# A change to a kernel

A Trainium2 kernel in raw Bass. Each change is traced through the code before it is run; then its result is given, and at the end why.

## The inputs

From the reference program:

~~~python
D_MODEL = 1024
BATCH = 1
SEQ = 256
DEPTH = 1
N_META = 16
GDN_HEADS = 8
GDN_DK = 128
GDN_DV = 128
CONV_WIDTH = 4
CHUNK = 64
ATT_HEADS = 8
ATT_KV_HEADS = 2
ATT_HD = 128
ATT_GROUP = ATT_HEADS // ATT_KV_HEADS
IDX_HEADS = 8
IDX_HD = 64
TOPK_MAX = 256
Q_BLOCK = 128
ROPE_THETA = 10000.0
D_FF = 4 * D_MODEL
EPS = 1e-6
GDN_QK_W = GDN_HEADS * GDN_DK
GDN_V_W = GDN_HEADS * GDN_DV
ATT_Q_W = ATT_HEADS * ATT_HD
ATT_KV_W = ATT_KV_HEADS * ATT_HD
SPLITS = (GDN_QK_W, GDN_QK_W, GDN_V_W, GDN_V_W, GDN_HEADS, GDN_HEADS,
          ATT_Q_W, ATT_KV_W, ATT_KV_W, IDX_HEADS * IDX_HD, IDX_HD, IDX_HEADS,
          D_MODEL, D_MODEL)
N_IN = sum(SPLITS)
DEPTH_2 = 2
N_A_LAYERS = DEPTH_2 // 2
N_B_LAYERS = DEPTH_2 - N_A_LAYERS
RET_HEADS = 4
RET_QK_DIM = D_MODEL // RET_HEADS
RET_V_DIM = 2 * RET_QK_DIM
RET_CHUNK = 128
DIFF_HEAD_DIM = 64
DIFF_HEADS = D_MODEL // (2 * DIFF_HEAD_DIM)
D_FF_2 = ((8 * D_MODEL // 3 + 127) // 128) * 128
CONV_WIDTH_2 = 3
ROPE_BASE = 10000.0
def setup_inputs(seed=0):
    out = dict(first_inputs(seed))
    for name, value in second_inputs(seed + 1).items():
        if name != "x":
            out[name + "_2"] = value
    return out
def setup_inputs(seed=0):
    import zlib
    import numpy as np
    out = dict(_drawn_inputs(seed))
    spreads = {}
    factors = {'post_mlp_norm': 2.693,
     'a_norm_post_2': 4.49,
     'kv_norm_2': 5.011,
     'b_norm_pre_2': 7.735,
     'b_norm_post_2': 63.671,
     'b_subln_2': 58.531,
     'ffn_norm_pre_2': 2.99,
     'ffn_norm_post_2': 4.402,
     'ffn_conv_b_2': 3.004}
    for name, (base, spread) in spreads.items():
        noise = np.random.default_rng([zlib.crc32(name.encode()), seed]).standard_normal(out[name].shape)
        drawn = base * np.exp(spread * noise) if base else spread * noise
        out[name] = __import__('jax').numpy.asarray(drawn.astype(out[name].dtype))
    for name, factor in factors.items():
        out[name] = (out[name] * factor).astype(out[name].dtype)
    return out
~~~

## The kernel

This version passes the check below. Parts that the changes do not touch are left out, as marked.

~~~python
import math
from contextlib import ExitStack
import numpy as np
import concourse.bass as bass
from concourse import mybir
F32 = mybir.dt.float32
F32R = mybir.dt.float32r
ALU = mybir.AluOpType
ACT = mybir.ActivationFunctionType
AX = mybir.AxisListType
P = 128
D = 1024
# ... lines 13 to 28 left out
STREAM = [("small", 1), ("qkv", 12), ("iq", 2), ("av", 1), ("ak", 1), ("aq", 4), ("gb", 4), ("z", 4),
          ("ga", 4), ("wbd", 4), ("wbg", 4), ("wout", 4), ("up", 16), ("down", 16), ("rq", 4), ("rk", 4),
          ("rv", 8), ("rg", 8), ("ro", 8), ("fu0", 22), ("fd0", 12), ("dk", 4), ("dq", 4), ("dv", 4),
          ("do", 4), ("fu1", 22), ("fd1", 12)]
FIRST = {}
# ... lines 34 to 78 left out
class Chain:
    def __init__(self, eng, sem):
        self.eng, self.sem, self.n = eng, sem, 0
    def link(self, ins):
        ins.then_inc(self.sem, 1)
        self.n = self.n + 1
        self.eng.wait_ge(self.sem, self.n)
def slots(eng, name, step, body=4, chain=None, links=0, lead=0):
    first, count = FIRST[name], dict(STREAM)[name]
    for j in range(lead):
        step(first + j, 0, j)
    loops = (count - lead) // body if count - lead >= 2 * body else 0
    if loops:
        before = chain.n if chain else 0
# ... lines 93 to 99 left out
    for j in range(lead + loops * body, count):
        step(first + j, 0, j)
def program(nc, stream, params, const1, const2, x_in, x_tok, gains, y_out):
    ctx = ExitStack()
    with ctx:
# ... lines 105 to 120 left out
        ones = nxt("ones", [P, P])
# ... lines 122 to 135 left out
        top8 = nxt("top8", [P, 8])
# ... lines 137 to 174 left out
        yt = at("yt", B + 101376, [P, 2, D])
        junk = at("junk", B + 92672, [P, D])
        gp = at("gp", B + 96768, [P, D])
# ... lines 178 to 250 left out
        PS = [ctx.enter_context(nc.psum_tensor(f"lin{n}", [P, 2, 512], F32)) for n in range(2)]
        AUX = [ctx.enter_context(nc.psum_tensor(f"aux{n}", [P, 512], F32)) for n in range(4)]
        def sem(name):
            return ctx.enter_context(nc.semaphore(name))
# ... lines 255 to 257 left out
        slot_done = sem("slot_done")
        pair_free = [sem(f"pair_free{n}") for n in range(2)]
# ... lines 260 to 270 left out
        dve_own = sem("dve_own")
        pool_own = sem("pool_own")
        named = {}
        def S(name):
            if name not in named:
                named[name] = sem(name)
            return named[name]
# ... lines 278 to 283 left out
        def use_loop(count, banks_names):
# ... lines 285 to 290 left out
            for n in range(4):
                filled[n] += per[n] * count
# ... lines 293 to 305 left out
        def pcol(name, n=0, count=1):
            return par[:, PCOL[name] + n:PCOL[name] + n + count]
        def pdyn(name, n, count=1):
            return par[:, bass.ds(PCOL[name] + n, count)]
# ... lines 310 to 351 left out
        for bank, name in ((0, "vt0_0"), (1, "kt0_0"), (2, "vt1_0"), (3, "kt1_0"), (0, "vt1_1"), (1, "kt1_1"),
                           (2, "gb0_0"), (3, "gb1_0"), (0, "gb1_1"), (1, "kk0_0"), (2, "kk1_0"), (3, "qk1_0"),
                           (0, "kk1_1"), (1, "qk1_1")):
            use(bank, name)
        for bank, a, g in FIRST_X[1]:
# ... lines 357 to 363 left out
        for bank, name in ((2, "r1_0"), (0, "gb2_0"), (1, "gb2_1"), (3, "r1_1")):
            use(bank, name)
        use_level("last1")
        for bank, name in ((2, "kk2_0"), (3, "qk2_0"), (0, "v1_0"), (1, "v1_1"), (2, "kk2_1"), (3, "qk2_1"),
                           (0, "vt2_0"), (1, "vt2_1"), (2, "o1_0"), (3, "s1_0"), (2, "o1_1"), (3, "s1_1")):
            use(bank, name)
        for bank, a, g in FIRST_X[2]:
# ... lines 371 to 375 left out
        for bank, name in ((0, "v2_0"), (1, "v2_1"), (2, "o2_0"), (3, "o2_1")):
# ... lines 377 to 386 left out
        for hh in range(4):
            use(hh, f"rs{hh}")
        for hh in range(5):
# ... lines 390 to 395 left out
        use_turn("diff")
# ... lines 397 to 409 left out
        def load_hi(s0, it):
# ... lines 411 to 413 left out
            if s0 >= RAW_N:
                nc.scalar.wait_ge(slot_done, s0 - RAW_N + 1 + 4 * it)
            nc.scalar.copy(whi[:, s0 % 4], raw[:, s0 % 4]).then_inc(hi_ready, 1)
        def load_lo(s0, it):
            if s0 >= NSLOT:
                return
            nc.vector.wait_ge(hi_ready, s0 + 1 + 4 * it)
            nc.vector.tensor_tensor(wlo[:, s0 % 4], raw[:, s0 % 4], whi[:, s0 % 4].bitcast(F32),
                                    ALU.subtract).then_inc(lo_ready, 1)
        def slot_in(s0, it):
            nc.tensor.wait_ge(lo_ready, s0 + 1 + 4 * it)
        def pair_in(u0, it, per):
            if u0 >= 2:
                nc.tensor.wait_ge(pair_free[u0 % 2], u0 // 2 + it * per)
# ... lines 428 to 436 left out
        def feature_slot(s0, pair, hi, lo, ready=None, pace=2):
            T = hi.shape[-1]
            step = pace if ready else KT
            for k1 in range(0, KT, step):
                if ready:
                    nc.tensor.wait_ge(S(ready), k1 // step + 1)
                for t in range(2):
                    for kt in range(k1, k1 + step):
                        ins = mm3(PS[pair][:, t, 0:T], s0, kt, slice(t * P, t * P + P), hi[:, kt], lo[:, kt], kt == 0,
# ... lines 446 to 452 left out
        POST = {"wout": "postmix", "down": "postmlp", "ro": "postret", "do": "postdiff", "fd0": "postffn0",
                "fd1": "postffn1"}
        PRE_GAIN = {"mlp": "pre_mlp", "ret": "a_pre", "ffn0": "f_pre0", "diff": "kv", "ffn1": "f_pre1"}
        LAYER_OF = {"mlp": "up", "ret": "rq", "ffn0": "fu0", "diff": "dk", "ffn1": "fu1"}
        GROUP = {"wout": 2, "down": 8, "ro": 4, "do": 2, "fd0": 6, "fd1": 6}
        pair_first = {}
        n = 0
        for name, count in STREAM:
            pair_first[name] = n
            n += count // GROUP.get(name, 1)
        def pe_layer(name, hi, lo, body=4, lead=0, ready=None, pace=2, pre=None):
            def step(s0, it, j):
# ... lines 465 to 467 left out
                feature_slot(s0, u0 % 2, hi, lo, ready=ready if j == 0 else None, pace=pace).then_inc(slot_done, 1)
# ... lines 469 to 473 left out
        def pe_post_layer(pe, name, hi, lo, ready, kts, count):
            tag, group = POST[name], GROUP[name]
            for j in range(dict(STREAM)[name]):
                s, g, half = FIRST[name] + j, j % group, j // group
                u = pair_first[name] + half
# ... lines 479 to 482 left out
                pe.wait_ge(S(ready), count(end))
                wh, wl = quarters(whi, s), quarters(wlo, s)
                for c in range(2):
                    for kt in range(4 * g, end):
                        xh, xl = (a[:, kt, c * P:c * P + P] for a in (hi, lo))
                        for n, (a, b) in enumerate(((xh, wh), (xh, wl), (xl, wh))):
                            ins = nc.tensor.matmul(PS[u % 2][:, c], a, b[:, kt - 4 * g], start=kt == 0 and n == 0,
                                                   stop=kt == kts - 1 and n == 2)
                    if c == 0 and g == group - 1:
                        ins.then_inc(S("tile_" + tag), 1)
                ins.then_inc(slot_done, 1)
# ... lines 494 to 513 left out
        def keep_warm(layer, n, slot=0):
            u = pair_first[layer] + slot
            pair_in(u, 0, 0)
            for _ in range(n):
                nc.tensor.matmul(PS[u % 2][:, 0, 0:P], ones[:], ones[:], start=True, stop=True)
# ... lines 519 to 522 left out
        def after(eng, name, it=0):
            bank, n, per = USE[name]
            eng.wait_ge(aux_free[bank], n + it * per)
        def pair_done(eng, u):
            eng.wait_ge(pair_free[u % 2], u // 2 + 1)
# ... lines 528 to 531 left out
        def _(sp):
# ... lines 533 to 544 left out
            with sp.Fori(1, NSLOT // 4) as it:
                for r in range(4):
                    sp.wait_ge(slot_done, it * 4 + (r - 3))
                    slot = stream[bass.ds(it * 4 + r, 1)].rearrange("o p k n -> (o p) k n")
                    sp.dma_start(raw[:, r], slot).then_inc(w_loaded[r], 16)
            for s in range(NSLOT // 4 * 4, NSLOT):
                sp.wait_ge(slot_done, s - 3)
# ... lines 552 to 565 left out
        def pool_gain(pool, name):
            n = list(POST).index(name)
            pool.dma_start(gp[:], gains[n]).then_inc(S("gain_" + POST[name]), 16)
# ... lines 569 to 603 left out
        def act_pre(act, own, pre):
# ... lines 605 to 611 left out
            for c in range(2):
                ins = nc.scalar.activation(yt[:, c], ht[:, c], ACT.Square, accum_out=s2[:, c:c + 1])
            own.link(ins)
            nc.scalar.activation(rcol[:], s2[:], ACT.Sqrt, scale=1.0 / D, bias=eps[:, 0:1]).then_inc(S("root_" + pre), 1)
            load_hi(FIRST[LAYER_OF[pre]] + 2, 0)
            if pre == "diff":
# ... lines 618 to 628 left out
        def act_layer_out(act, own, name, pre=None):
            tag, group, count = POST[name], GROUP[name], dict(STREAM)[name]
            nc.scalar.activation(gtmp[:, 2, 0, 1:2], eps[:, 0:1], ACT.Sqrt)
            for j in range(count):
                s, half = FIRST[name] + j, j // group
                u = pair_first[name] + half
                if j % group == group - 1:
                    for c in range(2):
                        if c:
                            act.wait_ge(slot_done, s + 1)
                        else:
                            act.wait_ge(S("tile_" + tag), half + 1)
                        n = 2 * half + c
                        nc.scalar.activation(junk[:, c * 512:c * 512 + 512], PS[u % 2][:, c], ACT.Square, accum_out=ss[:, n:n + 1])\
                            .then_inc(S("ss_" + tag), 1)
                        if half:
                            act.wait_ge(S("ss_" + tag), n + 1)
                            nc.scalar.activation(rc[:, c:c + 1], ss[:, n:n + 1], ACT.Sqrt, scale=1.0 / D,
                                                 bias=bs[:, c:c + 1]).then_inc(S("root_" + tag), 1)
                    if half == 0:
                        act.wait_ge(S("ss_" + tag), 2)
                        own.link(nc.scalar.activation(bs[:], ss[:, 0:2], ACT.Identity, scale=1.0 / D, bias=eps[:, 0:1]))
                if j < count - 1:
# ... lines 652 to 654 left out
        def act_body(act, own):
# ... lines 656 to 668 left out
            act.wait_ge(slot_done, 1)
            nc.scalar.copy(ik[:], PS[0][:, 0, 0:T1])
            nc.scalar.copy(smf[0:24], PS[0][0:24, 1, 0:T1]).then_inc(pair_free[0], 1)
            load_hi(3, 0)
            act.wait_ge(par_in, 16)
            def conv(s0, it, j):
# ... lines 675 to 677 left out
                act.wait_ge(slot_done, s0 + 1 + 4 * it)
                for t in range(2):
                    col = (2 * j + t) * 4 + 3 + it * 32
                    ins = nc.scalar.activation(ctmp[:, u0 % 2, t], PS[u0 % 2][:, t, 0:T1], ACT.Copy,
# ... lines 682 to 684 left out
                act.wait_ge(pair_free[u0 % 2], u0 // 2 + 1 + 2 * it)
# ... lines 686 to 696 left out
            def up(s0, it, j):
                u0 = pair_first["up"] + j
                load_hi(s0 + 3, it)
                act.wait_ge(pair_free[u0 % 2], u0 // 2 + 1 + 2 * it)
# ... lines 701 to 707 left out
        def act_attend(act, own):
# ... lines 709 to 714 left out
            def decay():
# ... lines 716 to 719 left out
                own.link(nc.scalar.activation(gtmp[:, 1], gtmp[:, 0], ACT.Abs))
                own.link(nc.scalar.activation(gtmp[:, 1], gtmp[:, 1], ACT.Exp, scale=-1.0))
                nc.scalar.activation(gtmp[:, 1], gtmp[:, 1], ACT.Ln, bias=ones[:, 0:1]).then_inc(S("g_ln"), 1)
            def project_out(name, j):
                s, u = FIRST[name] + j, pair_first[name] + j
                act.wait_ge(slot_done, s + 1)
                if name == "av":
                    nc.scalar.copy(av[:, 0:2], PS[u % 2][:, :, 0:NCOL])
                    nc.scalar.copy(av[0:META, 2], PS[u % 2][0:META, 0, NCOL:2 * NCOL]).then_inc(pair_free[u % 2], 1)
                elif name == "ak":
                    nc.scalar.copy(ak[:], PS[u % 2][:, :, 0:T1]).then_inc(pair_free[u % 2], 1)
                else:
                    dst = iq if name == "iq" else aq
                    nc.scalar.copy(dst[:, 2 * j:2 * j + 2], PS[u % 2][:, :, META:T1]).then_inc(pair_free[u % 2], 1)
                load_hi(s + 3, 0)
            def relus(t, half):
                W = META + P + t * P
                for hh in range(4 * half, 4 * half + 4):
                    b = full(act, f"idx{t}_{hh}")
                    n = t * H1 + hh
                    if n >= 4:
                        act.wait_ge(S("relu_used"), n - 3)
                    is_free(nc.scalar.activation(irelu[:, hh % 4, 0:W], b[:, 0:W], ACT.Relu), f"idx{t}_{hh}")
            for step in PROJECT:
                if step[0] == "idx":
                    relus(step[1], step[2])
                elif step[0] == "l2":
                    b = full(act, "l2sum")
                    is_free(nc.scalar.copy(rhead[0:16, 0:T1], b[0:16, 0:T1]), "l2sum")
                elif step[0] == "cum":
                    act.wait_ge(S("bcg"), 1)
                    own.link(nc.scalar.activation(kroot, knorm, ACT.Sqrt))
                elif step[0] in STEP_SLOTS:
                    project_out(step[0], step[1])
                    if step == ("iq", 1):
                        decay()
            gates = {"gb": gbs, "z": zs, "ga": gas}
            def gate_out(n, func=ACT.Copy):
                name, j = GATE_SLOTS[n]
                dst = gates[name]
                s, u = FIRST[name] + j, pair_first[name] + j
                act.wait_ge(slot_done, s + 1)
                nc.scalar.activation(dst[:, 2 * j:2 * j + 2], PS[u % 2][:, :, META:T1], func)\
                    .then_inc(pair_free[u % 2], 1)
                load_hi(s + 3, 0)
            def exponentials(t):
                W = META + P + t * P
                lm = lms[t]
                act.wait_ge(S("rmax"), t + 1)
                for hh in range(H1):
                    n = 8 * t + hh
                    ins = nc.scalar.activation(lm[:, hh, 0:W], lm[:, hh, 0:W], ACT.Exp, bias=rmax[:, n:n + 1],
                                               accum_out=rsum[:, n:n + 1])
                ins.then_inc(S("exp"), 1)
            after(act, "cum")
            nc.scalar.activation(ktsc[:], ktsc[:], ACT.Exp)
            nc.scalar.activation(kgrow, gcum[:], ACT.Exp)
            nc.scalar.activation(egl[:], egl[:], ACT.Exp).then_inc(S("decays"), 1)
            exponentials(0)
# ... lines 779 to 785 stand in the diff
                    if hh < H1 and hh % 2 == 0:
                        b = full(act, f"tr{t}_{hh}")
                        turned_used(act, t, hh)
                        if t:
                            nc.scalar.copy(pT[:, 0, 0:2], wide(b[:, 0:2 * P], P))
# ... lines 791 to 796 stand in the diff
                        g = hh // 4 - 1
                        b = full(act, f"pv{t}_{g}")
                        is_free(nc.scalar.copy(yo[:, 4 * g:4 * g + 4, t * P:t * P + P], wide(b[:], P)), f"pv{t}_{g}")
            for g in range(2):
                after(act, f"pv1_{g}")
                nc.scalar.copy(shi[:, 4 * g:4 * g + 4], yo[:, 4 * g:4 * g + 4]).then_inc(S("shi"), 1)
            token_values(act, 0, 0)
            gate_out(5, ACT.Silu)
            token_values(act, 1, 0)
            token_values(act, 1, 1)
            gate_out(6, ACT.Silu)
            gate_out(7, ACT.Silu)
            decay_maps(act, 0, 0)
            decay_maps(act, 1, 0)
            decay_maps(act, 1, 1)
            gate_out(8)
            gate_out(9)
            after_gate(act, 9)
            nc.scalar.activation(gbs[:], gbs[:], ACT.Sigmoid).then_inc(S("gbs"), 1)
            nc.scalar.activation(gas[:, 0:4], gas[:, 0:4], ACT.Sigmoid)
            gate_out(10, ACT.Sigmoid)
        def after_gate(eng, n):
            name, j = GATE_SLOTS[n]
            pair_done(eng, pair_first[name] + j)
        def token_values(act, s, g):
            b = full(act, f"vt{s}_{g}")
            probs = PROBLEMS[s][4 * g:4 * g + 4]
            for q, p_ in enumerate(probs):
                ins = nc.scalar.activation(vbs[s][:, 4 * g + q], b[:, q * P:q * P + P], ACT.Copy, scale=kroot[:, p_:p_ + 1])
            is_free(ins, f"vt{s}_{g}")
        def decay_maps(act, s, g):
            m = len(PROBLEMS[s][4 * g:4 * g + 4])
            a = slice(4 * g, 4 * g + m)
            act.wait_ge(S("dm_arg"), [1, 2, 4][s] + g)
            if s:
                name = f"gb{s}_{g}"
                is_free(nc.scalar.activation(eg[:, a], wide(AUX[USE[name][0]][:], P), ACT.Exp), name)
            nc.scalar.activation(dms[s][:, a], dms[s][:, a], ACT.Exp).then_inc(S("dm_exp"), 1)
        def turned_used(eng, t, hh):
            if hh >= 2 or t:
                t0, done = (t, hh - 2) if hh >= 2 else (t - 1, hh + 6)
                if done % 4 == 3:
                    full(eng, f"pv{t0}_{done // 4}")
                else:
                    eng.wait_ge(S("pv_mm"), pv_count(t0, done))
        def act_gdn(act, own):
            def branch(j):
                act.wait_ge(slot_done, FIRST["wbd"] + j + 1)
                load_hi(FIRST["wbd"] + 3 + j, 0)
            def level(kind, it=0):
                for _, a, g in LEVEL_X[LEVELS[kind][0]]:
                    m = min(4, len(PROBLEMS[a]) - 4 * g)
# ... lines 849 to 860 left out
            act.wait_ge(slot_done, s + 1)
            nc.scalar.activation(gas[:, 6:8], PS[u % 2][:, :, META:T1], ACT.Sigmoid).then_inc(pair_free[u % 2], 1)
# ... lines 863 to 911 left out
        def act_second(act, own):
            for name in ("rq", "rk"):
                for j in range(4):
                    s = FIRST[name] + j
                    act.wait_ge(slot_done, s + 1)
                    load_hi(s + 3, 0)
            def values(s0, it, j):
                u0 = pair_first["rv"] + j
                act.wait_ge(slot_done, s0 + 1 + 4 * it)
                for c in range(2):
                    ins = nc.scalar.activation(rv[:, c, bass.ds(j * NCOL + 4 * NCOL * it, NCOL)],
                                               PS[u0 % 2][:, c, 0:NCOL], ACT.Copy, scale=rcol[:, c:c + 1])
                ins.then_inc(pair_free[u0 % 2], 1)
# ... lines 925 to 928 left out
            def silu(j):
                pair_done(act, pair_first["rg"] + j)
# ... lines 931 to 977 left out
            for j in range(4):
                s, u = FIRST["dv"] + j, pair_first["dv"] + j
                act.wait_ge(slot_done, s + 1)
                for c in range(2):
                    ins = nc.scalar.activation(dv[:, c, j * NCOL:(j + 1) * NCOL], PS[u % 2][:, c, 0:NCOL], ACT.Copy,
                                               scale=rcol[:, c:c + 1])
                ins.then_inc(pair_free[u % 2], 1)
# ... lines 985 to 1012 left out
        def act_ffn(act, own, k):
# ... lines 1014 to 1016 left out
            def conv(s0, it, j):
                u0 = pair_first[f"fu{k}"] + j
                n0 = k * FT2 + j
                p = s0 % 2
                if j in (0, 2):
                    nc.scalar.activation(gtmp[:, 2, 0, 1:2], eps[:, 0:1], ACT.Silu)
                act.wait_ge(pair_free[u0 % 2], u0 // 2 + 1 + 2 * it)
                if n0 >= 2:
                    act.wait_ge(S("f_prod"), n0 - 1 + 4 * it)
                for t in range(2):
                    ins = nc.scalar.activation(ft[:, p, t], fy[:, p, t], ACT.Identity,
                                               scale=pdyn(f"f_conv{k}", (t * FT2 + j) * 3 + 2 + 12 * it),
                                               bias=pdyn(f"f_bias{k}", t * FT2 + j + 4 * it))
                ins.then_inc(S("f_tap"), 1)
                load_hi(s0 + 3, it)
                if j:
                    high(1 - p, bass.ds(j - 1 + 4 * it, 1), n0 - 1, it)
                act.wait_ge(S("f_conv"), n0 + 1 + 4 * it)
                nc.scalar.activation(fs[:, p], ft[:, p, 0], ACT.Silu).then_inc(S("f_silu"), 1)
            slots(act, f"fu{k}", conv, lead=2)
            last = FT2 - 1
            high((FIRST[f"fu{k}"] + last) % 2, slice(last, FT2), k * FT2 + last, 0)
            act_layer_out(act, own, f"fd{k}", "diff" if k == 0 else None)
        def dve_mix(dve, own):
            for n in range(2):
                dve.wait_ge(S("sq_mix"), 2 * n + 2)
                a, b = slice(4 * n, 4 * n + 2), slice(4 * n + 2, 4 * n + 4)
                nc.vector.tensor_tensor(sq[:, a], sq[:, a], sq[:, b], ALU.add).then_inc(S("sum_mix"), 1)
            after(dve, "norm_mix")
            own.link(nc.vector.reciprocal(rstd[:], rstd[:]))
            dve.wait_ge(gain_in, 16)
            def low(c):
                dve.wait_ge(S("xhi_mix"), c + 1)
                a = slice(2 * c, 2 * c + 2)
                nc.vector.tensor_tensor(xlo[:, a], xf[:, a], xhi[:, a].bitcast(F32), ALU.subtract)\
                    .then_inc(S("xlo_mix"), 1)
            def scaled(c):
                for kt in (2 * c, 2 * c + 1):
                    ins = nc.vector.scalar_tensor_tensor(xf[:, kt], h[:, kt], pcol("pre_mix", kt), rstd[:], ALU.mult,
                                                         ALU.mult)
                ins.then_inc(S("xf_mix"), 1)
            scaled(0)
            for c in range(4):
                if c < 3:
                    scaled(c + 1)
                low(c)
        def dve_layer_out(dve, own, name, pre=None):
            tag, group, count = POST[name], GROUP[name], dict(STREAM)[name]
            for j in range(count):
                s, half = FIRST[name] + j, j // group
                u = pair_first[name] + half
                if j % group == group - 1:
                    a = slice(half * 512, half * 512 + 512)
                    if half == 0:
# ... lines 1071 to 1083 stand in the diff
                            for b in range(4):
# ... lines 1085 to 1091 stand in the diff
            for b in range(4):
                dve.wait_ge(S("xhi_" + pre), b + 1)
                k = AUX[USE[f"turn_{pre}{b}"][0]]
                for q in range(2):
                    kt = 2 * b + q
                    ins = nc.vector.scalar_tensor_tensor(xlo[:, kt, 0:SEQ], k[:, q * SEQ:q * SEQ + SEQ],
                                                         pcol(PRE_GAIN[pre], kt), xhi[:, kt, 0:SEQ].bitcast(F32),
                                                         ALU.mult, ALU.subtract)
                    ins.then_inc(S("xlo_" + pre), 1)
            dve.wait_ge(S("root_" + pre), 1)
            nc.vector.reciprocal(rcol[:], rcol[:]).then_inc(S("r_" + pre), 1)
            if pre != "diff":
# ... lines 1104 to 1109 stand in the diff
        def dve_idle_layer(name):
            def step(s0, it, j):
                load_lo(s0 + 3, it)
            slots(nc.vector, name, step)
        def dve_body(dve, own):
            dve_mix(dve, own)
            load_lo(0, 0)
            load_lo(1, 0)
            load_lo(2, 0)
            load_lo(3, 0)
            dve.wait_ge(par_in, 16)
            def conv(s0, it, j):
                u0 = pair_first["qkv"] + j
                dve.wait_ge(S("conv_tap"), j + 1 + 4 * it)
                for tap in (2, 1, 0):
                    sh = 3 - tap
                    for t in range(2):
                        col = (2 * j + t) * 4 + tap + it * 32
                        ins = nc.vector.scalar_tensor_tensor(
                            ctmp[:, u0 % 2, t, sh:T1], PS[u0 % 2][:, t, 0:T1 - sh], pdyn("conv", col),
                            ctmp[:, u0 % 2, t, sh:T1], ALU.mult, ALU.add)
                    if tap:
                        own.link(ins)
                ins.then_inc(pair_free[u0 % 2], 1)
                load_lo(s0 + 3, it)
            slots(dve, "qkv", conv, chain=own, links=2)
            dve.wait_ge(c1_in, 16)
            dve.wait_ge(S("conv_silu"), 12)
            todo = list(rotations())
            def rotate(step):
                name, x, W, c, sn, t0 = todo[step]
                n = x.shape[1]
                b = full(dve, name)
                is_free(nc.vector.tensor_tensor(ctmp[:, 0, 0:n, 0:W], wide(b[:, 0:n * W], W),
                                                bc(cst(sn, lo=t0, n=W), n), ALU.mult), name)
                after(dve, name)
                own.link(nc.vector.tensor_tensor(x, x, bc(cst(c, lo=t0, n=W), n), ALU.mult))
                nc.vector.tensor_tensor(x, x, ctmp[:, 0, 0:n, 0:W], ALU.add).then_inc(S("rope"), 1)
                dve.wait_ge(S("rope"), step + 1)
            def scores(t, half):
                W = META + P + t * P
                for hh in range(4 * half, 4 * half + 4):
                    after(dve, f"idx{t}_{hh}")
                    w = wix[:, t, hh:hh + 1]
                    n = t * H1 + hh
                    if n:
                        dve.wait_ge(S("relu_used"), n)
                    if hh == 0:
                        ins = nc.vector.scalar_tensor_tensor(iscore[:, 0:W], irelu[:, hh % 4, 0:W], w,
                                                             cst("past", lo=t * T1, n=W), ALU.mult, ALU.add)
                    else:
                        ins = nc.vector.scalar_tensor_tensor(iscore[:, 0:W], irelu[:, hh % 4, 0:W], w, iscore[:, 0:W],
                                                             ALU.mult, ALU.add)
                    ins.then_inc(S("relu_used"), 1)
            def top_bias(t):
# ... lines 1165 to 1168 left out
                for _ in range(ROUNDS):
                    own.link(nc.vector.max(top8[:], iscore[:, 0:W]))
                    own.link(nc.vector.match_replace(iscore[:, 0:W], top8[:], iscore[:, 0:W], TAKEN))
                own.link(nc.vector.scalar_tensor_tensor(ibias[:, 0:W], iscore[:, 0:W], TAKEN, eps[:, 2:3].to_broadcast([P, W]),
                                                        ALU.is_equal, ALU.mult))
                own.link(nc.vector.scalar_tensor_tensor(ibias[:, 0:W], ibias[:, 0:W], -BIG, past, ALU.add, ALU.add))
# ... lines 1175 to 1178 left out
            def decay_finish():
                dve.wait_ge(S("g_ln"), 1)
                own.link(nc.vector.scalar_tensor_tensor(gtmp[:, 0], gtmp[:, 0], 0.0, gtmp[:, 1], ALU.max, ALU.add))
# ... lines 1182 to 1186 left out
            def decay_meta():
# ... lines 1188 to 1193 left out
                own.link(nc.vector.reciprocal(kgain, knorm))
# ... lines 1195 to 1202 left out
            def decay_sums():
                b = full(dve, "cum")
                own.link(nc.vector.tensor_copy(gcum[:], b[:, 0:17]))
# ... lines 1206 to 1208 left out
            def low_of(name, j):
                dve.wait_ge(lo_ready, FIRST[name] + j)
                load_lo(FIRST[name] + j, 0)
            decay_argument()
            for step in PROJECT:
                if step[0] == "iq":
                    load_lo(FIRST["iq"] + step[1] + 3, 0)
# ... lines 1216 to 1243 left out
            for t in range(2):
# ... lines 1245 to 1247 left out
                own.link(nc.vector.reciprocal(rinv[:, 8 * t:8 * t + 8], rsum[:, 8 * t:8 * t + 8]))
# ... lines 1249 to 1268 left out
            for j in range(4):
                s, u = FIRST["wbg"] + j, pair_first["wbg"] + j
                a = slice(2 * j, 2 * j + 2)
                dve.wait_ge(slot_done, s + 1)
                nc.vector.tensor_tensor(merged[:, a], PS[u % 2][:, :, 0:SEQ], gas[:, a], ALU.mult)\
                    .then_inc(pair_free[u % 2], 1)
                pair_done(dve, u)
# ... lines 1276 to 1279 left out
                load_lo(s + 3, 0)
            dve_layer_out(dve, own, "wout", "mlp")
            def up(s0, it, j):
                u0 = pair_first["up"] + j
                p = u0 % 2
                dve.wait_ge(slot_done, s0 + 1 + 4 * it)
                if j >= 2:
                    dve.wait_ge(S("uhi"), j - 1 + 4 * it)
                nc.vector.scalar_tensor_tensor(rt[:, p], PS[p][:, :, 0:SEQ], 0.0, bc(rstd[:, 0:SEQ], 2), ALU.max,
                                               ALU.mult).then_inc(pair_free[p], 1)
                load_lo(s0 + 3, it)
                dve.wait_ge(pair_free[p], u0 // 2 + 1 + 2 * it)
                own.link(nc.vector.tensor_tensor(ut[:, p], rt[:, p], rt[:, p], ALU.mult))
# ... lines 1293 to 1299 left out
        def dve_gdn(dve, own):
            def branch(j):
                s, u = FIRST["wbd"] + j, pair_first["wbd"] + j
                dve.wait_ge(slot_done, s + 1)
                if j == 0:
                    dve.wait_ge(S("gbs"), 1)
                nc.vector.tensor_tensor(m1[:, 2 * j:2 * j + 2], PS[u % 2][:, :, 0:SEQ], gbs[:, 2 * j:2 * j + 2],
                                        ALU.mult).then_inc(pair_free[u % 2], 1)
# ... lines 1308 to 1315 left out
            def decay_arg(s, g):
# ... lines 1317 to 1321 left out
                if s == 0:
                    dve.wait_ge(S("dm_arg"), 1)
                    is_free(nc.vector.tensor_scalar(top8[:, 0:1], ones[:, 0:1], 1.0, None, ALU.mult), "gb0_0")
            def triangles(s, g):
# ... lines 1326 to 1330 left out
                own.link(nc.vector.tensor_tensor(dms[s][:, a], dms[s][:, a], gain, ALU.mult))
# ... lines 1332 to 1387 left out
            def low_next():
                load_lo(FIRST["z"] + 3 + low_at[0], 0)
# ... lines 1390 to 1401 left out
            own.link(nc.vector.tensor_tensor(ktsc[:, 8:9], ktsc[:, 8:9], kgain[:, 16:17], ALU.mult))
# ... lines 1403 to 1478 left out
        def low_after(j):
            load_lo(FIRST["wbd"] + j + 3, 0)
        def dve_head_norm(dve, own, tag, gain, branch=None):
# ... lines 1482 to 1494 left out
            own.link(ins)
# ... lines 1496 to 1517 left out
        def dve_second(dve, own):
            dve.wait_ge(c2_in, 16)
            nc.vector.tensor_tensor(rcs[:, 0], cst("rcos", t=c2), rstd[:, 0:SEQ], ALU.mult)
            own.link(nc.vector.tensor_tensor(rcs[:, 1], cst("rsin", t=c2), rstd[:, 0:SEQ], ALU.mult))
            cos, sin = rcs[:, 0], rcs[:, 1]
            for name, dst in (("rq", rq), ("rk", rk)):
                for j in range(4):
                    s, u = FIRST[name] + j, pair_first[name] + j
                    dve.wait_ge(slot_done, s + 1)
                    x = PS[u % 2][:, :, 0:SEQ]
                    nc.vector.tensor_tensor(rt1[:], x, bc(cos, 2), ALU.mult)
                    nc.vector.tensor_tensor(rt2[:], x, bc(sin, 2), ALU.mult).then_inc(pair_free[u % 2], 1)
                    pair_done(dve, u)
                    nc.vector.tensor_tensor(dst[:, 2 * j], rt1[:, 0], rt2[:, 1], ALU.subtract)
                    own.link(nc.vector.tensor_tensor(dst[:, 2 * j + 1], rt1[:, 1], rt2[:, 0], ALU.add))
                    load_lo(s + 3, 0)
            nc.vector.tensor_scalar(top8[:, 0:1], ones[:, 0:1], 1.0, None, ALU.mult).then_inc(S("rqk"), 1)
# ... lines 1535 to 1540 left out
            def gate(j):
                s, u = FIRST["rg"] + j, pair_first["rg"] + j
                dve.wait_ge(slot_done, s + 1)
                nc.vector.tensor_tensor(rg[:, 2 * j:2 * j + 2], PS[u % 2][:, :, 0:SEQ], bc(rstd[:, 0:SEQ], 2),
                                        ALU.mult).then_inc(pair_free[u % 2], 1)
                if j < 3:
                    load_lo(s + 3, 0)
            def finish(hh):
                a = slice(4 * hh, 4 * hh + 4)
                after(dve, f"rn{hh}")
                own.link(nc.vector.reciprocal(rrn[:, hh % 2], rrn[:, hh % 2]))
                own.link(nc.vector.tensor_tensor(ro[:, a], ro[:, a], bc(rrn[:, hh % 2], 4), ALU.mult))
# ... lines 1553 to 1566 left out
            for name, dst in (("dk", dk), ("dq", dq)):
                for j in range(4):
# ... lines 1569 to 1575 left out
                    dve.wait_ge(slot_done, s + 1)
                    nc.vector.tensor_tensor(dst[:, 2 * j:2 * j + 2], PS[u % 2][:, :, 0:SEQ], bc(rstd[:, 0:SEQ], 2),
                                            ALU.mult).then_inc(pair_free[u % 2], 1)
                    load_lo(s + 3, 0)
                if name == "dk":
                    for n in range(2):
                        own.link(nc.vector.tensor_tensor(am[:, n, 0:64], pcol("lam", 128 * n, 64),
# ... lines 1583 to 1586 left out
            own.link(nc.vector.scalar_tensor_tensor(lamt[:, 4:5], lamt[:, 2:3], LAMBDA_INIT, lamt[:, 3:4], ALU.add,
                                                    ALU.subtract))
            for n in range(4):
# ... lines 1590 to 1602 left out
                if n < 3:
                    load_lo(FIRST["dv"] + n + 3, 0)
            for t in range(2):
                W = P + t * P
                for n in range(4):
                    dve.wait_ge(S("exp2"), 2 * n + t + 1)
                    own.link(nc.vector.reciprocal(dinv[:, t, 4 * n:4 * n + 4], dsum[:, t, 4 * n:4 * n + 4]))
                    own.link(nc.vector.tensor_scalar(dinv2[:, t, 2 * n:2 * n + 2], dinv[:, t, 4 * n + 1:4 * n + 4:2],
# ... lines 1611 to 1614 left out
                    own.link(ins)
# ... lines 1616 to 1619 left out
            load_lo(FIRST["dv"] + 6, 0)
# ... lines 1621 to 1623 left out
        def dve_ffn(dve, own, k):
            def conv(s0, it, j):
                u0 = pair_first[f"fu{k}"] + j
                p = s0 % 2
                dve.wait_ge(slot_done, s0 + 1 + 4 * it)
                nc.vector.tensor_tensor(fy[:, p], PS[u0 % 2][:, :, 0:SEQ], bc(rstd[:, 0:SEQ], 2), ALU.mult)\
                    .then_inc(pair_free[u0 % 2], 1)
                load_lo(s0 + 2, it)
                dve.wait_ge(S("f_tap"), k * FT2 + j + 1 + 4 * it)
                for tap in (1, 0):
# ... lines 1634 to 1639 left out
                    if tap:
                        own.link(ins)
                ins.then_inc(S("f_conv"), 1)
            slots(dve, f"fu{k}", conv, chain=own, links=1)
            load_lo(FIRST[f"fd{k}"] + 2, 0)
            dve_layer_out(dve, own, f"fd{k}", "diff" if k == 0 else None)
        def pe_norm_mix(pe):
            b = fill("norm_mix")
            keep_warm("small", 10)
            for kt in (0, 1, 4, 5):
                if kt % 4 == 0:
                    pe.wait_ge(S("sum_mix"), kt // 4 + 1)
                ins = nc.tensor.matmul(b[:, 0:T1], ones[:], sq[:, kt], start=kt == 0, stop=kt == 5)
            is_full(ins, "norm_mix")
            keep_warm("small", 18)
        def pe_small(pe):
            u = slice(0, P), slice(P, P + 24)
            out = PS[0][:, 0, 0:T1], PS[0][0:24, 1, 0:T1]
# ... lines 1658 to 1668 left out
            ins.then_inc(slot_done, 1)
        def pe_body(pe):
# ... lines 1671 to 1676 left out
            pair_done(pe, 0)
# ... lines 1678 to 1682 left out
            def project(name, j):
# ... lines 1684 to 1686 left out
                if name == "av":
                    for c, (t0, m) in enumerate(CHUNKS):
                        out = PS[u % 2][0:m, c, 0:NCOL] if c < 2 else PS[u % 2][0:m, 0, NCOL:2 * NCOL]
# ... lines 1690 to 1694 left out
                ins.then_inc(slot_done, 1)
            def feature_part(s, pair, k0, k1):
                for kt in range(k0, k1):
                    for t in range(2):
                        ins = mm3(PS[pair][:, t, META:T1], s, kt, slice(t * P, t * P + P), xhi[:, kt, META:T1],
                                  xlo[:, kt, META:T1], kt == 0, kt == KT - 1)
                return ins
            def gate_part(n, k0, k1):
                name, j = GATE_SLOTS[n]
                s, u = FIRST[name] + j, pair_first[name] + j
                if k0 == 0:
                    slot_in(s, 0)
                    pair_in(u, 0, 0)
                ins = feature_part(s, u % 2, k0, k1)
                if k1 == KT:
                    ins.then_inc(slot_done, 1)
            def rotation(step):
                name, x, W, c, sn, t0 = todo[step]
                turn = cst("turni" if c == "cosi" else "turna")
                if name == "rot_ik":
                    pair_done(pe, 0)
                elif name[:6] == "rot_iq":
                    pair_done(pe, pair_first["iq"] + int(name[6:]))
                elif name[:6] == "rot_ak":
                    pair_done(pe, pair_first["ak"])
                else:
                    pair_done(pe, pair_first["aq"] + int(name[6:]))
# ... lines 1722 to 1725 left out
            def index_scores(t, half):
                W = META + P + t * P
                pe.wait_ge(S("rope"), 3)
                for hh in range(4 * half, 4 * half + 4):
# ... lines 1730 to 1732 left out
                                             stop=True), f"idx{t}_{hh}")
            def decay_meta():
                pe.wait_ge(S("bg"), 1)
                b = fill("sel")
                nc.tensor.matmul(b[:, 0:16], cst("spread", META), bg[0:META, 2, :], start=True, stop=True)
                after(pe, "l2t")
                is_full(nc.tensor.matmul(b[:, 16:24], cst("spread", META), kmeta, start=True, stop=True), "sel")
            def head_rows():
                after(pe, "l2sum")
                b = fill("l2t")
                for c, (t0, m) in enumerate(CHUNKS):
                    ins = nc.tensor.transpose(b[0:m, 16 * c:16 * c + 16], rhead[0:16, t0:t0 + m], ident[0:16, 0:16])
                is_full(ins, "l2t")
            def decay_sums():
                pe.wait_ge(S("bcg"), 1)
                b = fill("cum")
                g = bcg[:, 1]
                nc.tensor.matmul(b[:, 0:16], cst("upper"), g[:, 0:16], start=True, stop=True)
                nc.tensor.matmul(b[:, 16:17], cst("upper16"), g[:, 16:17], start=True, stop=True)
                nc.tensor.matmul(b[:, 20:28], ones[:], g[:, 0:8], start=True, stop=True)
                is_full(nc.tensor.matmul(b[:, 28:29], cst("ones16"), g[:, 16:17], start=True, stop=True), "cum")
            def logits(t, h0, h1):
                W = META + P + t * P
                for hh in range(h0, h1):
                    b = fill(f"log{t}_{hh}")
                    is_full(nc.tensor.matmul(b[:, 0:W], aq[:, hh, t * P:t * P + P], ak[:, hh // 4, 0:W], start=True,
                                             stop=True), f"log{t}_{hh}")
            for step in PROJECT:
                if step[0] == "rot":
                    rotation(step[1])
                elif step[0] == "idx":
                    index_scores(step[1], step[2])
                elif step[0] == "l2":
                    pe_head_sums(pe, "l2sum", ((sqq, "l2sq", 1), (sqk, "l2sq", 2)), T1, 16)
                elif step[0] == "l2t":
                    head_rows()
                elif step[0] == "sel":
                    decay_meta()
                elif step[0] == "cum":
                    decay_sums()
                elif step[0] in STEP_SLOTS:
                    project(step[0], step[1])
            gate_part(0, 0, 2)
            rotation(8)
            gate_part(0, 2, 5)
            pe.wait_ge(S("rope"), 9)
            logits(0, 0, 4)
            gate_part(0, 5, 6)
            logits(0, 4, 6)
            gate_part(0, 6, 7)
            logits(0, 6, 8)
# ... lines 1784 to 1790 stand in the diff
                    if hh % 4 == 0 and hh < H1:
                        pe.wait_ge(S("prob"), 2 * t + hh // 4 + 1)
                    if hh < H1:
                        b = fill(f"tr{t}_{hh}")
                        for c, (t0, m) in enumerate(CHUNKS):
                            if c == 1 and t == 0:
                                continue
                            ins = nc.tensor.transpose(b[0:m, c * P:c * P + P], lms[t][:, hh, t0:t0 + m], ident)
                        is_full(ins, f"tr{t}_{hh}")
                        gate_part(3 + t, hh, hh + 1)
                    if hh:
                        g = hh - 1
                        after(pe, f"tr{t}_{g}")
                        name = f"pv{t}_{g // 4}"
                        b = fill(name) if g % 4 == 0 else AUX[USE[name][0]]
                        cs = [c for c in range(3) if t or c != 1]
                        for c in cs:
                            m = CHUNKS[c][1]
                            ins = nc.tensor.matmul(b[:, (g % 4) * P:(g % 4) * P + P],
                                                   av[0:m, c, (g // 4) * P:(g // 4) * P + P], pT[0:m, g % 2, c],
                                                   start=c == 0, stop=c == 2)
                        if g % 4 == 3:
                            is_full(ins, name)
                        else:
                            ins.then_inc(S("pv_mm"), 1)
            gate_part(5, 0, 4)
            pe.wait_ge(S("meta_kv"), 1)
            pe_turned(pe, "vt", 0, 0)
            pe_turned(pe, "kt", 0, 0)
            gate_part(5, 4, 8)
            pe_turned(pe, "vt", 1, 0)
            pe_turned(pe, "kt", 1, 0)
            gate_part(6, 0, 4)
            pe_turned(pe, "vt", 1, 1)
            pe_turned(pe, "kt", 1, 1)
            gate_part(6, 4, 8)
            gate_part(7, 0, 4)
            pe_decays(pe, 0, 0)
            pe_decays(pe, 1, 0)
            gate_part(7, 4, 8)
            pe_decays(pe, 1, 1)
            pe_products(pe, "kk", 0, 0)
            gate_part(8, 0, 4)
            pe_products(pe, "kk", 1, 0)
            pe_products(pe, "qk", 1, 0)
            gate_part(8, 4, 8)
            gate_part(9, 0, 4)
            pe_products(pe, "kk", 1, 1)
            pe_products(pe, "qk", 1, 1)
            gate_part(9, 4, 8)
            gate_part(10, 0, 4)
            pe_first_level(pe, 1)
            gate_part(10, 4, 8)
            gate_part(11, 0, 8)
# ... lines 1845 to 1882 left out
        def pe_gdn(pe):
            def branch(j, k0, k1):
# ... lines 1885 to 1888 left out
                for kt in range(k0, k1):
                    for t in range(2):
                        ins = mm3(PS[u % 2][:, t, 0:SEQ], s, kt, slice(t * P, t * P + P), shi[:, kt], slo[:, kt], kt == 0,
                                  kt == KT - 1)
                if k1 == KT:
                    ins.then_inc(slot_done, 1)
# ... lines 1895 to 2024 left out
        def pe_head_sums(pe, name, parts, T, heads, first=None):
# ... lines 2026 to 2030 left out
            for src, sem_name, count in parts:
                for hh in range(8):
                    if count:
                        pe.wait_ge(S(sem_name), count)
# ... lines 2035 to 2055 left out
        def pe_token_slot(name, s0, it, j, hi, lo):
# ... lines 2057 to 2059 left out
            for c in range(2):
                ins = token_slot(s0, PS[u0 % 2][:, c, 0:NCOL], hi, lo, slice(0, NCOL), P, c * P)
            ins.then_inc(slot_done, 1)
        def pe_tokens(pe, name, hi, lo):
            slots(pe, name, lambda s0, it, j: pe_token_slot(name, s0, it, j, hi, lo))
        def pe_second(pe):
# ... lines 2066 to 2078 left out
            pair_done(pe, pair_first["rv"] + 6)
            pair_done(pe, pair_first["rv"] + 7)
            def gate(j):
# ... lines 2082 to 2084 left out
                feature_slot(s, u % 2, x_hi, x_lo).then_inc(slot_done, 1)
# ... lines 2086 to 2097 left out
            def squares(hh):
# ... lines 2099 to 2101 left out
                for e in range(4):
                    ins = nc.tensor.matmul(b[:, 0:SEQ], ones[:], rsq[:, hh % 2, e], start=e == 0, stop=e == 3)
# ... lines 2104 to 2111 left out
            pe_turn(pe, "postffn0", "diff")
            pe_layer("dk", x_hi, x_lo, ready="xlo_diff", pace=1, pre="diff")
            pe.wait_ge(S("x2lo"), 1)
            pe_layer("dq", x2hi, x2lo)
            for n in range(4):
                pe_token_slot("dv", FIRST["dv"] + n, 0, n, x_hi, x_lo)
                pair_done(pe, pair_first["dq"] + n)
# ... lines 2119 to 2155 left out
        def _(pool):
            own = Chain(pool, pool_own)
            nc.gpsimd.memset(ones[:], 1.0)
# ... lines 2159 to 2221 left out
def laid_out(v):
# ... lines 2223 to 2228 left out
    parts = {"small": small, "qkv": w[:, 0:3072], "iq": iq, "av": av, "ak": ak, "aq": aq, "z": gz, "ga": gate_a,
# ... lines 2230 to 2232 left out
             "fd0": v["ffn_w_down_2"][0], "fd1": v["ffn_w_down_2"][1], "dk": kv[:, 0:1024], "dv": kv[:, 1024:2048],
             "dq": v["b_w_q_2"][0], "do": v["b_w_out_2"][0]}
    made = []
    for name, count in STREAM:
        if name[:2] == "fu":
            s = pairs_of(v["ffn_w_up_2"][int(name[2])])
        elif name in ("wout", "down", "ro", "do", "fd0", "fd1"):
# ... lines 2240 to 2242 left out
        assert s.shape[0] == count, (name, s.shape, count)
# ... lines 2244 to 2275 left out
~~~

## The check

Each version is built for the chip and then run in the instruction-level simulator with its race detector on. The run must end, and the outputs must be finite and agree with the reference within bounds. A version can fail by a data race, a semaphore race, a deadlock, NaN or inf, wrong values, a read of memory that it has not written, or a refusal by the build. The simulator fills memory that was never written with NaN and refuses most reads of bytes that still belong to an earlier tile. The race detector takes semaphore waits and drains, with what follows from them, as order. Queue order serves between TensorE's matmuls and transposes, except in the row-tile case below; on another engine it does not order a compute instruction's write after an earlier compute instruction's read, whatever the distance. It also counts as data races, when nothing orders them, two engines on one PSUM bank and 32-partition quadrant, reads included; two matmuls from different row tiles of one tiling mode into one bank and quadrant; and two Pool instructions in which different Q7 cores both read or both write the same 16 partitions, the cores being counted from each operand's start partition. A wait on an engine's compute instruction covers its earlier compute instructions. Most reads of SBUF or PSUM bytes last written under another tensor's name are refused, padding included.

## Change 1, to the kernel above

~~~diff
--- before.py
+++ after.py
@@ -779,7 +779,6 @@
             gate_out(0)
             exponentials(1)
             gate_out(1)
-            gate_out(2)
             act.wait_ge(S("relu_used"), 16)
             for t in range(2):
                 for hh in range(H1 + 1):
@@ -791,6 +790,8 @@
                         else:
                             nc.scalar.copy(pT[:, 0, 0], b[:, 0:P])
                         is_free(nc.scalar.copy(pT[0:META, 0, 2], b[0:META, 2 * P:3 * P]), f"tr{t}_{hh}")
+                    if t == 0 and hh == 2:
+                        gate_out(2)
                     if hh == H1:
                         gate_out(3 + t, (ACT.Copy, ACT.Silu)[t])
                     if hh % 4 == 0 and hh:
@@ -1071,13 +1072,15 @@
                         dve.wait_ge(S("gain_" + tag), 16)
                         dve.wait_ge(S("ht_in"), 16)
                     for c in range(2):
-                        dve.wait_ge(S("ss_" + tag), 2 * half + c + 1)
-                        ins = nc.vector.tensor_tensor(yt[:, c, a], PS[u % 2][:, c], gp[:, a], ALU.mult)
                         if c:
-                            ins.then_inc(pair_free[u % 2], 1)
-                            pair_done(dve, u)
+                            dve.wait_ge(slot_done, s + 1)
                         else:
-                            own.link(ins)
+                            dve.wait_ge(S("tile_" + tag), half + 1)
+                        own.link(nc.vector.tensor_tensor(yt[:, c, a], PS[u % 2][:, c], gp[:, a], ALU.mult))
+                        if c and not half:
+                            dve.wait_ge(S("ss_" + tag), 2)
+                            nc.vector.tensor_scalar(top8[:, 0:1], ones[:, 0:1], 1.0, None, ALU.mult)\
+                                .then_inc(pair_free[u % 2], 1)
                         if half:
                             dve.wait_ge(S("root_" + tag), c + 1)
                             own.link(nc.vector.reciprocal(rc[:, c:c + 1], rc[:, c:c + 1]))
@@ -1085,7 +1088,10 @@
                                 f = slice(256 * b, 256 * b + 256)
                                 nc.vector.scalar_tensor_tensor(ht[:, c, f], yt[:, c, f], rc[:, c:c + 1], ht[:, c, f],
                                                                ALU.mult, ALU.add).then_inc(S("h_" + tag), 1)
-                if j < count - 1:
+                        if c and half:
+                            nc.vector.tensor_scalar(top8[:, 0:1], ones[:, 0:1], 1.0, None, ALU.mult)\
+                                .then_inc(pair_free[u % 2], 1)
+                if j < count - 1 and (j < count - 2 or name != "fd0"):
                     load_lo(s + 3, 0)
             if not pre:
                 return
@@ -1104,6 +1110,8 @@
                 dve.wait_ge(S("xlo_" + pre), KT)
                 for b in range(4):
                     is_free(nc.vector.tensor_scalar(top8[:, b:b + 1], ones[:, 0:1], 1.0, None, ALU.mult), f"turn_{pre}{b}")
+            if pre == "diff":
+                load_lo(s + 2, 0)
             if pre[:3] != "ffn":
                 load_lo(s + 3, 0)
             after(dve, "rstd_" + pre)
@@ -1784,7 +1792,8 @@
             gate_part(0, 7, 8)
             for q in range(4):
                 logits(1, 2 * q, 2 * q + 2)
-                gate_part(1, 2 * q, 2 * q + 2)
+                gate_part(1, q, q + 1)
+            gate_part(1, 4, 8)
             gate_part(2, 0, 8)
             for t in range(2):
                 for hh in range(H1 + 1):
~~~

### Trace

1. The hunks in order.
 - ACT, before the loop: `gate_out(2)` goes. It touches the pair of gate 2, `slot_done`, `pair_free`, and `load_hi` of gate 5's slot.
 - ACT, in the loop: `gate_out(2)` returns at t = 0, hh = 2, after the `tr0_2` copies.
 - DVE, `dve_layer_out`: the wait before the read of `PS[u % 2][:, c]` changes from `ss_` to `tile_`/`slot_done`. The product is linked on `dve_own`. `pair_free` is raised by a small write of `top8[:, 0:1]`.
 - DVE, same function: that token for half 1 follows the residual updates. `load_lo(s + 3)` is skipped at j = count - 2 for `fd0`.
 - DVE, tail: `load_lo(s + 2, 0)` is added for `pre == "diff"`.
 - PE: `gate_part(1, 2q, 2q + 2)` becomes one k tile per q, then `gate_part(1, 4, 8)`.

2. Moved `gate_out(2)`, PE side. Does PE need gate 2's pair freed before ACT reaches hh = 2? PE does `gate_part(2, 0, 8)` before the loop, so `slot_done` for gate 2 needs nothing from the loop. Inside it, t = 0 runs `gate_part(3, hh, hh + 1)`; at hh = 0 `pair_in` asks for the previous user of that pair. STREAM places gb, z and ga consecutively, so gate 3 follows gate 1 on its pair, and `gate_out(1)` is still before the loop. Gate 4 needs gate 2's pair only at t = 1, hh = 0, after ACT's t = 0, hh = 2. This closes.

3. Moved `gate_out(2)`, weights. Gate 3's high half comes from `gate_out(0)`, gate 4's from `gate_out(1)`, gate 5's from `gate_out(2)`. Gate 5 is first multiplied at `gate_part(5, 0, 4)`, after the loop. The `load_hi` order is unchanged, since `gate_out(3)` comes at t = 0, hh = 8. Can the DVE wait for gate 5's high half before giving `prob`? PE needs `prob` 1 for tr0_0 to tr0_3, and ACT now reaches `gate_out(2)` after tr0_2. A `load_lo` of gate 5 ahead of `prob` 1 would close a cycle. The DVE lines that decide this are left out, so no finding rests on it.

4. The PE regrouping of gate 1. With q = 0..3, k tiles 0, 1, 2, 3 are issued, then 4 to 7. `k0 == 0` holds once, and `k1 == KT` holds once, at the final call, so `slot_done` rises once. The accumulation flags go by `kt == 0` and `kt == KT - 1`. The logits between write AUX banks, separate tensors from PS. The sums are complete and `logits(1, ...)` order is unchanged. Closed.

5. `dve_layer_out`, the read. Trip: name `wout`, group 2, count 4. At j = 0 only the loads run. At j = 1, half = 0, u = `pair_first["wout"]`.
 ACT executes `act.wait_ge(S("tile_" + tag), half + 1)`, i.e. `tile_postmix >= 1`, then `activation(junk..., PS[u % 2][:, 0], ACT.Square, ...)`, with the completion raising `ss_postmix` to 1.
 DVE formerly waited `ss_postmix >= 1` for c = 0, which put its read behind ACT's read. Now it waits `gain_postmix >= 16`, `ht_in >= 16` and `tile_postmix >= 1`, then does `tensor_tensor(yt[:, 0, a], PS[u % 2][:, 0], gp[:, a], ALU.mult)`.

6. Are those two reads in one bank? PS is `[P, 2, 512]` fp32, so each c spans 2048 bytes per partition: one bank. Both operands cover all 128 partitions, hence all four quadrants. The Trainium skill's PSUM page says that any two different engines on one bank and quadrant at once raise the collision error, and that it names ScalarE-read with VectorE-read explicitly. The check also counts reads.

7. Does any other edge order them? Search from ACT's read to DVE's read: ACT's signal is `ss_postmix`, and DVE now waits for it only after the c = 1 product (`if c and not half: dve.wait_ge(S("ss_" + tag), 2)`). That protects the `pair_free` increment, too late for the products. The last DVE wait on ACT before that is `load_lo(s + 3, 0)` at j = 0, on `hi_ready`; its producer is ACT's `load_hi` of that slot, ahead of the Square at j = 1 in the loop. Completion of that copy says nothing about the later Square.
 From DVE's read to ACT's read: ACT waits for `tile_postmix`, raised by TensorE when the c = 0 group ends, and for `slot_done`. DVE's product raises only `dve_own`, which ACT does not wait for in the printed code. Both engines are released by one TensorE increment.

8. The second column, c = 1: DVE waits `slot_done >= s + 1`, and ACT waits for the same value before its Square on `PS[u % 2][:, 1]`. Same hole. On the last trip, half = 1, j = 3, DVE waits `tile_postmix >= 2`, reads bank c = 0, and only afterwards waits `root_` 1, which follows from ACT's `ss_` of that column. Again the order comes after the read. The same function serves `down`, `ro`, `do`, `fd0` and `fd1`, so the pattern recurs.

9. The `pair_free` tokens. For half 0, the link covers both DVE products, and `ss_ >= 2` covers both Squares, so the increment covers all readers. For half 1, c = 1, `root_ >= 2` follows ACT's `ss_` wait for that column, and the products are linked. One increment per pair, as before. `top8[:, 0:1]` and `ones[:, 0:1]` are ordinary SBUF fp32 operands on VectorE; `top8` is not read in this function's printed lines. The dropped `pair_done(dve, u)` is replaced by `own.link`, which orders the yt write before the update. Closed.

10. The fd0 loads. count = 12: j = 10 formerly loaded slot fd0 + 13 = dk + 1, and j = 9 still loads dk + 0. After the loop s = fd0 + 11, so `load_lo(s + 2)` is dk + 1 and `load_lo(s + 3)` is dk + 2: order and number unchanged. `pre` is "diff" exactly when k = 0. The added load follows the `xlo_diff` products, so PE can begin dk + 0, which needs its own slot and those products. No cycle shows.

11. Weighing. The read pair in steps 5 to 8 is unordered on every schedule, starts at `wout`, and is a bank conflict by the check's stated rule. The only rival is the possible cycle in step 3, which rests on unprinted DVE lines. The forecast is a data race reported on the PS banks between ScalarE's Square and VectorE's gain product.

Verdict before the run: it fails with a data race (chance of passing: 3 in 100).

### Result

The version failed with a data race.

~~~text
PsumBankConflict: PSUM bank conflict (core 0): Activation READ(lin1) and the earlier DVE READ(lin1) both use PSUM bank 2, partitions 0-31, and nothing orders them: the earlier instruction is DVE instruction #456 and engine Activation is only synchronized with DVE instructions through #453.
Prior Instruction I-3313 : DVE TensorTensor wait:S[tile_postmix]>=1 out=[dt.float32@yt_102_set:[[2048, 128], [1, 512]]] in=[dt.float32@lin1_set:[[1024, 128], [1, 512]], dt.float32@gp_104_set:[[1024, 128], [1, 512]]] op=AluOpType.mult  update:S[dve_own]++1
Current Instruction I-1057 : ACT Activation wait:S[tile_postmix]>=1 out=[dt.float32@junk_103_set:[[1024, 128], [1, 512]], dt.float32@ss_71_set:[[4, 128], [1, 1]]] in=[dt.float32@lin1_set:[[1024, 128], [1, 512]], 0, 1, 0] func=ActivationFunctionType.Square  update:S[ss_postmix]++1
~~~

## Trying a fix

Steps 5 to 8 found it: I-3313, the DVE product, and I-1057, ACT's Square, both wait for `tile_postmix` >= 1 and read lin1, bank 2. ACT is synchronized only through DVE #453, not #456. The product needs `ss_` before it, for both columns and halves.

~~~diff
--- before.py
+++ after.py
@@ -1073,8 +1073,5 @@
                         dve.wait_ge(S("ht_in"), 16)
                     for c in range(2):
-                        if c:
-                            dve.wait_ge(slot_done, s + 1)
-                        else:
-                            dve.wait_ge(S("tile_" + tag), half + 1)
+                        dve.wait_ge(S("ss_" + tag), 2 * half + c + 1)
                         own.link(nc.vector.tensor_tensor(yt[:, c, a], PS[u % 2][:, c], gp[:, a], ALU.mult))
                         if c and not half:
~~~

Each `ss_` count completes after that column's Square, so every product in the six layers now follows ACT's read; ACT waits on neither product, so no cycle arises. The later wait for 2 becomes redundant, and each pair still gets one `pair_free` increment. The run reached `wout`, past the doubtful `gate_out(2)` cycle of step 3. The remaining risk is a hidden fault in the late tokens or the moved `fd0` load, whose order and number look unchanged. Chance of passing: 88 in 100.

The patched version passed the check.

The run confirms that the order removes the race and that the load, token and gate moves pass beside it; it tested no hunk alone, and the patched version was not run on a chip. The patch cures the fault and gives up the overlap of each gain product with the Square of its column. The `ss_` wait for 2 is left redundant. Reading the patch as covering all six layers rests partly on left-out calls; that no deadlock arises is shown by the passing run.

## Why change 1 failed

The check's rule decides the case: two engines on one PSUM bank and quadrant need an order, reads included. Before the change, the wait for `S("ss_" + tag)` at `2 * half + c + 1` stood before each product. Since `ss_` rises when the Square completes, it gave that order.

A chip can be harmed too, where the two reads overlap in time: the Trainium skill's PSUM page measures ScalarE-read with VectorE-read on one bank as `PSUM_COLLISION`, with mostly wrong data.

The trace in hindsight. The forecast was right. Step 5 decided it by setting the two waits on `tile_postmix` side by side; steps 6 and 7 supplied the bank and the missing edge.

Step 7's place for the preceding `load_hi` rests on left-out lines of `act_layer_out`; the message confirms its conclusion for the first pair. Step 8's second column, second half and other layers were not run to a report.

Step 3 left open a cycle through the moved `gate_out(2)`. The patched version keeps that move and passes, so the check meets no deadlock there. The regrouping of gate 1 in step 4, the tokens of step 9 and the `fd0` loads of step 10 are kept as well.

To carry over. When a change replaces a wait on another engine's PSUM read by a wait on the matmul that released it, check whether anything still orders the two readers if they share a bank and quadrant: two reads can collide there too. A later wait that guards only the freeing token does not order the reads.
